# A change to a kernel

A Trainium2 kernel in Tile. Each change is traced through the code before it is run; then its result is given, and at the end why.

## The inputs

From the reference program:

~~~python
D_MODEL = 1024
BATCH = 1
SEQ = 256
DEPTH = 1
CHUNK = 64
LEFT_CHUNKS = 8
BAND = LEFT_CHUNKS + 1
N_HEADS = 16
HEAD_DIM = 64
D_ATTN = N_HEADS * HEAD_DIM
MAX_REL = 128
D_RNN = D_MODEL
N_RG_BLOCKS = 16
RG_BLOCK = D_RNN // N_RG_BLOCKS
CONV_W = 4
RG_C = 8.0
D_FF = ((8 * D_MODEL // 3 + 255) // 256) * 256
IN_COLS = 3 * D_ATTN + 2 * D_RNN + 2 * D_MODEL
EPS = 1e-6
NEG_INF = -1e30
DEPTH_2 = 2
N_A = DEPTH_2 // 2
N_B = DEPTH_2 - N_A
D_FF_2 = ((8 * D_MODEL // 3 + 127) // 128) * 128
FFN_RES_SCALE = 0.5
D_A = 2 * D_MODEL
CHUNK_2 = 128
SGU_GROUPS = 8
SGU_GROUP_DIM = D_A // SGU_GROUPS
SB_HEADS = 16
SB_HEAD_DIM = D_MODEL // SB_HEADS
SB_KV_HEADS = 4
SB_GROUP = SB_HEADS // SB_KV_HEADS
Q_BLOCK = 128
NORM_EPS = 1e-6
LN_EPS = 1e-5
_drawn_inputs = setup_inputs
def setup_inputs(seed=0):
    out = dict(first_inputs(seed))
    for name, value in second_inputs(seed + 1).items():
        if name != "x":
            out[name + "_2"] = value
    return out
def setup_inputs(seed=0):
    import zlib
    import numpy as np
    out = dict(_drawn_inputs(seed))
    spreads = {}
    factors = {'b_merge': 25.842,
     'conv_b': 3.2,
     'b_rg_r': 45.292,
     'b_rg_i': 30.01,
     'ffn_norm_2': 3.855,
     'mix_norm_2': 3.931,
     'a_ln_g_2': 32.289,
     'a_ln_b_2': 32.185,
     'a_b_s_2': 4.838,
     'kv_norm_2': 19.639,
     'final_norm_2': 8.295}
    for name, (base, spread) in spreads.items():
        noise = np.random.default_rng([zlib.crc32(name.encode()), seed]).standard_normal(out[name].shape)
        drawn = base * np.exp(spread * noise) if base else spread * noise
        out[name] = __import__('jax').numpy.asarray(drawn.astype(out[name].dtype))
    for name, factor in factors.items():
        out[name] = (out[name] * factor).astype(out[name].dtype)
    return out
~~~

## The kernel

This version passes the check below. Parts that the changes do not touch are left out, as marked.

~~~python
import numpy as np
import concourse.bacc as bacc
import concourse.bass as bass
import concourse.tile as tile
from concourse import mybir
from concourse.bass_utils import run_bass_kernel_spmd
from concourse.masks import make_identity
F32 = mybir.dt.float32
F32R = mybir.dt.float32r
BF16 = mybir.dt.bfloat16
AF = mybir.ActivationFunctionType
ALU = mybir.AluOpType
AX = mybir.AxisListType.X
PSUM = bass.MemoryType.PSUM
S = 256
D = 1024
# ... lines 17 to 34 stand in the diff
    return [[("A", w, cts[i]), ("A", w, cts[i + 1])] for i in range(0, len(cts), 2)]
def rplan(w, n):
    return [[("R", w, i), ("R", w, i + 1)] for i in range(0, n, 2)]
def make_plan():
# ... lines 39 to 47 left out
    g += kplan("w_o", (0, 1, 2, 3)) + kplan("w_o", (4, 5, 6, 7))
    g += ffn_plan("f0")
    g += ffn_plan("f1")
    for c in range(4):
# ... lines 52 to 59 stand in the diff
PLAN = make_plan()
PARAMS = [
    ("norm_mix_g", 8), ("conv_w", 32), ("conv_b", 8), ("b_r", 8), ("b_i", 8), ("lam", 8),
    ("b_merge", 16), ("norm_ffn_g", 8), ("final_norm_g", 8), ("ffn_norm", 32), ("mix_norm", 16),
    ("ln_g", 16), ("ln_b", 16), ("kv_norm", 8), ("final_norm", 8),
# ... lines 65 to 70 left out
class Builder:
    def __init__(self, tc, dram, pools):
        self.tc, self.nc, self.dram = tc, tc.nc, dram
        self.cp, self.rawp, self.hlp, self.accp, self.wkp = pools
        self.gi = 0
        self.preps = 0
        self.loads = 0
        self.raw = {}
        self.hl = {}
        self.gens = []
        self.R = None
        self.rcol = None
    def sb(self, name, shape, dt=F32):
        return self.cp.tile(shape, dt, tag=name, name=name)
    def wk(self):
# ... lines 86 to 120 stand in the diff
        for _ in range(n):
            keep = []
            for g in self.gens:
                try:
                    next(g)
                    keep.append(g)
                except StopIteration:
                    pass
            self.gens = keep
    def drain(self):
        while self.gens:
            self.rounds(1)
# ... lines 133 to 151 stand in the diff
        self.mm(out, wh, xh, start, False)
        self.mm(out, wh, xl, False, False)
        self.mm(out, wl, xh, False, stop)
    def pe_k(self, h, l, kp, xs, outs):
# ... lines 156 to 169 left out
    def pe_r(self, h, l, zh, zl, accs, first, last):
        for o in range(8):
            s = slice(o * 128, o * 128 + 128)
            self.mm3(accs[o // 2][:, o % 2, :], h[:, s], l[:, s], zh, zl,
                     start=(first and o % 2 == 0), stop=last)
# ... lines 175 to 185 left out
    def par(self, name, i, n=1):
        return self.P[:, OFF[name] + i:OFF[name] + i + n]
    def split_h(self, p, src, g, xs):
        for f in range(2):
            k = 2 * p + f
            self.nc.scalar.activation(xs[0][:, k, :], src[p][:, f, :], AF.Copy, scale=self.par(*g(k)))
    def split_l(self, p, src, g, xs):
        for f in range(2):
            k = 2 * p + f
            self.nc.vector.scalar_tensor_tensor(
                xs[1][:, k, :], src[p][:, f, :], self.par(*g(k)), xs[0][:, k, :].bitcast(F32),
                op0=ALU.mult, op1=ALU.subtract)
    def squares(self, src, dst):
        nc = self.nc
        for p in range(4):
            nc.scalar.activation(dst[p], src[p], AF.Square)
        for p in range(1, 4):
            nc.vector.tensor_tensor(dst[0], dst[0], dst[p], op=ALU.add)
    def stat_mm(self, acc, st, col, first):
        for t in range(2):
            for f in range(2):
# ... lines 207 to 231 stand in the diff
        self.nc.vector.tensor_tensor(dst, bank, self.Rpair(), op=ALU.mult)
    def hl_split(self, src, zh, zl):
        self.nc.scalar.activation(zh, src, AF.Copy)
        self.nc.vector.tensor_tensor(zl, src, zh.bitcast(F32), op=ALU.subtract)
    def resid(self, p, bank, scale):
        if scale == 1.0:
            self.nc.vector.tensor_tensor(self.X[p], bank, self.X[p], op=ALU.add)
        else:
            self.nc.vector.scalar_tensor_tensor(self.X[p], bank, scale, self.X[p], op0=ALU.mult, op1=ALU.add)
    def setup(self):
        nc, dram = self.nc, self.dram
        self.P = self.sb("par", [128, NPAR])
        self.X = [self.sb(f"x{p}", [128, 2, 256]) for p in range(4)]
        self.XS = (self.sb("xh", [128, 8, 256], F32R), self.sb("xl", [128, 8, 256], F32R))
        self.RR = [self.sb(f"rr{i}", [128, 8, 256], F32R) for i in range(4)]
        self.SA = self.sb("sa", [128, 8 * 259])
        self.SL = {c: self.sb("s" + c, [128, 2048]) for c in "bcdfgh"}
        self.ident = self.sb("ident", [128, 128])
        self.ones = self.sb("ones", [128, 128])
# ... lines 251 to 269 stand in the diff
        nc.gpsimd.memset(self.mhalf, -0.5)
        nc.gpsimd.memset(self.tiny, 2.0 ** -115)
    def view(self, c, n):
        t = self.SL[c]
        w = 2048 // n
        return [t[:, i * w:(i + 1) * w].rearrange("p (a b) -> p a b", b=256) for i in range(n)]
    def start_k(self, kinds, outs, mids=None):
        for gi in range(2):
            self.group(kinds, lambda c, h, l, s: self.pe_k(h, l, s[2], self.XS, outs))
    def block1(self):
        nc, dram = self.nc, self.dram
        SA, SL, RR = self.SA, self.SL, self.RR
        g = lambda k: ("norm_mix_g", k)
# ... lines 283 to 292 stand in the diff
        nc.gpsimd.dma_start(gw, dram["gates"])
        xc = SL["b"].rearrange("p (a b) -> p a b", b=256)
        rt = SL["c"].rearrange("p (a b) -> p a b", b=256)
        it = SL["d"].rearrange("p (a b) -> p a b", b=256)
        gr = SL["f"].rearrange("p (a b) -> p a b", b=256)
        gb = SL["g"].rearrange("p (a b) -> p a b", b=256)
        ga = SL["h"].rearrange("p (a b) -> p a b", b=256)
# ... lines 300 to 319 stand in the diff
                self.mulR(dst[:, 2 * p:2 * p + 2, :], bank)
                yield
            return f
        for p in range(4):
            a_group(mul_ev(gr, p))
# ... lines 325 to 328 left out
        V = SL["c"].rearrange("p (t c) -> p t c", c=1024)
        for cg in range(2):
            banks = [self.wk(), self.wk()]
# ... lines 332 to 336 left out
            for gi in range(2):
                self.group((("K", "w_in"),) * 2,
                           lambda c, h, l, s: self.pe_nat(h, l, s[2], self.XS, banks),
                           end=(lambda: self.spawn(v_ev())) if gi else None)
        qk = self.carve("b", 0, 2, 512)
        PT = self.carve("b", 1024, 2, 384) + self.carve("d", 1536, 1, 384) + self.carve("f", 1536, 1, 384)
        bias = self.carve("d", 0, 2, 768)
        sS = self.carve("f", 0, 4, 384)
        small = self.sb("att", [128, 4, 8])
        OH, OL = RR[2], RR[3]
        def att(j, bank, s_alloc, t_alloc):
# ... lines 348 to 362 left out
            ss = [sS[(2 * j + h) % 4] for h in range(2)]
# ... lines 364 to 369 left out
            def exps(h):
                nc.scalar.activation(ss[h][:, 0:128], ss[h][:, 0:128], AF.Exp, bias=sm[h][:, 0:1],
                                     accum_out=sm[h][:, 2:3])
                nc.scalar.activation(ss[h][:, 128:384], ss[h][:, 128:384], AF.Exp, bias=sm[h][:, 1:2],
                                     accum_out=sm[h][:, 3:4])
# ... lines 375 to 384 left out
            yield
            exps(1)
            norm(0)
# ... lines 388 to 393 stand in the diff
                tps.append(pt)
                for c in range(3):
                    self.nc.tensor.transpose(pt[:, c * 128:(c + 1) * 128], ss[h][:, c * 128:(c + 1) * 128], self.ident)
            pts = [PT[(2 * j + h) % 4] for h in range(2)]
            nc.scalar.activation(pts[0], tps[0][:, 0:384], AF.Copy)
            yield
# ... lines 400 to 410 stand in the diff
            pool = self.wk if j in (0, 6, 7) else self.acc
            bank = self.wk()
            self.group((w, w), lambda c, h, l, s: self.pe_a(h, l, self.XS, bank[:, c, :], c == 0),
                       end=lambda: self.spawn(att(j, bank, pool, pool)))
        qk_group(0)
        accs = [self.acc() for _ in range(4)]
# ... lines 417 to 433 left out
        def merge(p):
            sl = slice(2 * p, 2 * p + 2)
# ... lines 436 to 442 left out
        self.drain()
        gf = lambda k: ("norm_ffn_g", k)
        for half in range(2):
            b = [self.wk(), self.wk()]
            outs = [b[0][:, 0, :], b[0][:, 1, :], b[1][:, 0, :], b[1][:, 1, :]]
            def fin(b=b, half=half):
                for i in range(2):
                    p = 2 * half + i
                    self.resid(p, b[i], 1.0)
                    self.split_h(p, self.X, gf, self.XS)
                for i in range(2):
                    self.split_l(2 * half + i, self.X, gf, self.XS)
# ... lines 455 to 459 left out
    def carve(self, c, off, n, w):
        return [self.SL[c][:, off + i * w:off + (i + 1) * w] for i in range(n)]
    def lru(self, xr, xc, rt, it, gr, gb, ga, gw):
        nc, P = self.nc, self.par
        SA, SL, RR = self.SA, self.SL, self.RR
        A2 = SA[:, 0:2048]
        def conv(k):
            nc.scalar.activation(xc[:, k, :], xr[:, k, 0:256], AF.Identity, bias=P("conv_b", k), scale=P("conv_w", k))
            for j in range(1, 4):
                nc.vector.scalar_tensor_tensor(xc[:, k, :], xr[:, k, j:j + 256], P("conv_w", 8 * j + k), xc[:, k, :],
                                               op0=ALU.mult, op1=ALU.add)
        def c_const():
# ... lines 472 to 482 left out
            for d in (11, 9, 7, 5, 3, 1):
                nc.vector.tensor_tensor(u, u, q, op=ALU.mult)
                nc.vector.tensor_scalar(u, u, 1.0 / d, None, op0=ALU.add)
            nc.vector.tensor_tensor(u, u, s, op=ALU.mult)
            nc.vector.tensor_scalar(ng, ng, 0.0, None, op0=ALU.max)
            nc.vector.scalar_tensor_tensor(u, u, 2.0, ng, op0=ALU.mult, op1=ALU.add)
            nc.vector.tensor_scalar(self.c8, u, 8.0, None, op0=ALU.mult)
# ... lines 490 to 512 stand in the diff
                nc.scalar.activation(it[:, k, :], banks[1][:, f, :], AF.Sigmoid, bias=P("b_i", k))
            yield
            sl = slice(2 * p, 2 * p + 2)
            nc.vector.tensor_tensor(it[:, sl, :], it[:, sl, :], xc[:, sl, :], op=ALU.mult)
# ... lines 517 to 539 left out
        for k in range(8):
            nc.vector.tensor_tensor_scan(hh[:, k, :], aa[:, k, :], it[:, k, :], 0.0, op0=ALU.mult, op1=ALU.add)
            if k % 2:
                sl = slice(k - 1, k + 1)
                nc.scalar.activation(gr[:, sl, :], gr[:, sl, :], AF.Gelu_apprx_tanh)
                yield
        for p in range(4):
            sl = slice(2 * p, 2 * p + 2)
# ... lines 548 to 557 left out
        for k in range(8):
            nc.scalar.activation(ga[:, k, :], ga[:, k, :], AF.Sigmoid, bias=P("b_merge", k))
            if k % 2:
                yield
# ... lines 562 to 583 stand in the diff
        tmp = [self.SA[:, i * 512:(i + 1) * 512].rearrange("p (a b) -> p a b", b=256) for i in range(4)]
        def ev(j, bank):
            t = tmp[j % 4]
            self.mulR(t, bank)
            yield
            nc.scalar.activation(t[:, 0, :], t[:, 0, :], AF.Silu)
            yield
            nc.vector.tensor_tensor(t[:, 1, :], t[:, 0, :], t[:, 1, :], op=ALU.mult)
            yield
            self.hl_split(t[:, 1, :], HH[:, j % 8, :], HL[:, j % 8, :])
            yield
# ... lines 595 to 617 stand in the diff
            self.resid(p, bank, scale)
            self.split_h(p, self.X, g, xs)
        def fin_l(p):
            self.split_l(p, self.X, g, xs)
        return fin, fin_l
    def block2(self):
        nc, dram, P = self.nc, self.dram, self.par
        SA, SL, RR = self.SA, self.SL, self.RR
        XG = self.view("c", 4)
        def fin(p, bank):
            self.resid(p, bank, 1.0)
            for f in range(2):
                k = 2 * p + f
                nc.vector.tensor_scalar(XG[p][:, f, :], self.X[p][:, f, :], P("final_norm_g", k), None, op0=ALU.mult)
            self.split_h(p, XG, lambda k: ("ffn_norm", k), self.XS)
        def fin_l(p):
            self.split_l(p, XG, lambda k: ("ffn_norm", k), self.XS)
        self.ffn("f0", fin, fin_l)
        sq2 = self.view("d", 4)
# ... lines 637 to 665 stand in the diff
                                            op=ALU.mult)
                    yield
                    yield
            self.spawn(mat())
        fin, fin_l = self.boundary(0.5, lambda k: ("mix_norm", k))
        self.ffn("f1", fin, fin_l, stats=(sa, sbb))
        self.squares(self.X, self.sq)
        fin, fin_l = self.boundary(1.0, lambda k: ("ffn_norm", 8 + k))
# ... lines 674 to 685 stand in the diff
        kb, vb = self.acc(), self.acc()
        def kv_emit(c, h, l, s):
            kp = s[2]
            XH, XL = KX
            for kk in range(2):
                k = 2 * kp + kk
                for o in range(2):
                    sl = slice(kk * 512 + o * 128, kk * 512 + o * 128 + 128)
                    self.mm3(kb[:, o, :], h[:, sl], l[:, sl], XH[:, k, :], XL[:, k, :], k == 0 and o == 0, k == 7)
                sl = slice(kk * 512 + 256, kk * 512 + 512)
                for t in range(2):
                    ts = slice(t * 128, t * 128 + 128)
                    self.mm(vb[:, t, :], XH[:, k, ts], h[:, sl], k == 0 and t == 0, False)
                    self.mm(vb[:, t, :], XH[:, k, ts], l[:, sl], False, False)
# ... lines 700 to 737 stand in the diff
        vg = [SL["c"], SL["d"]]
        u = [SL["f"].rearrange("p (a b) -> p a b", b=256), SL["g"].rearrange("p (a b) -> p a b", b=256)]
        e1 = SL["h"].rearrange("p (a b) -> p a b", b=128)
# ... lines 741 to 748 left out
        nc.gpsimd.affine_select(out=ws, in_=ws, pattern=[[0, 8], [1, 128]], compare_op=ALU.is_ge, fill=0.0,
                                base=0, channel_multiplier=-1)
        def row_sums():
            nc.gpsimd.dma_start(bs, dram["bs"].partition_broadcast(128))
            wsf = ws.rearrange("p g t -> p (g t)")
            bk = [self.wk().rearrange("p a b -> p (a b)") for _ in range(2)]
# ... lines 755 to 786 left out
        for cg in range(4):
            banks = [self.acc(), self.acc()]
            for gi in range(2):
                def mid():
                    if cg == 0 and gi == 0:
                        return
                    if cg == 1 and gi == 0:
                        self.stats_b()
# ... lines 795 to 801 stand in the diff
            d = u[p // 4][:, 2 * (p % 4):2 * (p % 4) + 2, :]
            self.mulR(d, bank)
            yield
# ... lines 805 to 826 left out
        for p in range(8):
            bank = self.wk()
            def end():
                self.spawn(u_ev(bank, p))
                if p >= 2:
                    self.spawn(mix(p - 2))
            self.group((a, a), lambda c, h, l, s: self.pe_a(h, l, self.XS, bank[:, c, :], c == 0), end=end)
        accs = [self.acc() for _ in range(4)]
        for r in range(7):
# ... lines 836 to 838 left out
            self.group((("R", "a_out"),) * 2,
                       lambda c, h, l, s: self.pe_r(h, l, UH[s[2] // 8][:, s[2] % 8, :], UL[s[2] // 8][:, s[2] % 8, :],
                                                    accs, s[2] == 0, False), mid=mid2)
        self.drain()
        self.tail_group("a_out", (14, 15), lambda k: (UH[1][:, k % 8, :], UL[1][:, k % 8, :]), accs,
                        lambda p: fin(p, accs[p]), fin_l)
    def stick(self, Kt, Vt, fin, fin_l):
# ... lines 846 to 925 stand in the diff
                       lambda c, h, l, s: self.pe_r(h, l, OH[:, s[2], :], OL[:, s[2], :], accs, s[2] == 0, False),
                       mid=launch, end=launch)
        self.drain()
# ... lines 929 to 942 stand in the diff
def build(tc, dram):
    with tc.manual_schedule(), \
            tc.tile_pool(name="const", bufs=1) as cp, \
            tc.tile_pool(name="raw", bufs=NRAW) as rawp, \
            tc.tile_pool(name="hl", bufs=NB) as hlp, \
            tc.tile_pool(name="accp", bufs=4, space=PSUM) as accp, \
            tc.tile_pool(name="wkp", bufs=4, space=PSUM) as wkp:
# ... lines 950 to 955 left out
def stick_order():
    cols = []
    for T in range(8):
        kp, t = divmod(T, 4)
# ... lines 960 to 975 left out
    for gi, g in enumerate(PLAN):
# ... lines 977 to 987 left out
    src = {
        "norm_mix_g": i["norm_mix_g"], "conv_w": i["conv_w"], "conv_b": i["conv_b"], "b_r": i["b_rg_r"],
        "b_i": i["b_rg_i"], "lam": i["rg_lambda"], "b_merge": i["b_merge"], "norm_ffn_g": i["norm_ffn_g"],
        "final_norm_g": i["final_norm_g"], "ffn_norm": i["ffn_norm_2"], "mix_norm": i["mix_norm_2"],
        "ln_g": i["a_ln_g_2"], "ln_b": i["a_ln_b_2"], "kv_norm": i["kv_norm_2"], "final_norm": i["final_norm_2"],
    }
    return np.ascontiguousarray(
        np.concatenate([np.asarray(src[n]).reshape(c, 128) for n, c in PARAMS], 0).T)
# ... lines 996 to 1012 left out
def kernel(**inputs):
    i = {k: np.asarray(v) for k, v in inputs.items()}
    arrays = {
        "x": lay_tokens(i["x"]),
        "w": lay_weights(i),
        "par": lay_params(i),
# ... lines 1019 to 1032 stand in the diff
~~~

## The check

Each version is built for the chip and then run in the instruction-level simulator with its race detector on. The run must end, and the outputs must be finite and agree with the reference within bounds. A version can fail by a data race, a semaphore race, a deadlock, NaN or inf, wrong values, a read of memory that it has not written, or a refusal by the build. The simulator fills memory that was never written with NaN and refuses most reads of bytes that still belong to an earlier tile. Tile gives a tile its slot at its first write; tiles of one tag take their slots in the order in which the code first writes them, while other ready work may be reordered; a deadlock over slots is found when the kernel is built.

## Change 1, to the kernel above

~~~diff
--- before.py
+++ after.py
@@ -17,18 +17,28 @@
 FF = 2816
 NJ = FF // 128
 NEG = -1e30
-NB = 4
+NB = 8
 LA = NB - 1
 NRAW = 3
 def ffn_plan(n):
     w, o = f"{n}_in", f"{n}_out"
     g = [[("K", w, kp, (0, NJ, 1, NJ + 1)) for kp in pair] for pair in ((0, 1), (2, 3))]
-    for d in range(1, NJ // 2):
-        for j in (2 * d, 2 * d + 1):
-            g.append([("A", w, j), ("A", w, NJ + j)])
-        g.append([("R", o, 2 * d - 2), ("R", o, 2 * d - 1)])
-    g.append([("R", o, NJ - 2), ("R", o, NJ - 1)])
+    for kind, i in ffn_order():
+        if kind == "G":
+            g.append([("A", w, i), ("A", w, NJ + i)])
+        else:
+            g.append([("R", o, 2 * i), ("R", o, 2 * i + 1)])
     return g
+def ffn_order():
+    seq, j, r = [("G", 2), ("G", 3), ("G", 4), ("R", 0)], 5, 1
+    while j < NJ:
+        for _ in range(2):
+            if j < NJ:
+                seq.append(("G", j))
+                j += 1
+        seq.append(("R", r))
+        r += 1
+    return seq + [("R", i) for i in range(r, NJ // 2)]
 def kplan(w, cts):
     return [[("K", w, kp, cts) for kp in pair] for pair in ((0, 1), (2, 3))]
 def aplan(w, cts):
@@ -52,8 +62,8 @@
         g += kplan("a_in", tuple(16 + 4 * c + i for i in range(4)))
     g += aplan("a_in", range(16)) + rplan("a_out", 16)
     g += ffn_plan("f2")
+    g += ffn_plan("f3")
     g += kplan("kv", (0, 1, 2, 3))
-    g += ffn_plan("f3")
     g += aplan("q2", range(8)) + rplan("o2", 8)
     g += ffn_plan("f4")
     return g
@@ -86,35 +96,35 @@
         return self.wkp.tile([128, 2, 256], F32, tag="wk", name="wk")
     def acc(self):
         return self.accp.tile([128, 2, 256], F32, tag="acc", name="acc")
-    def load(self):
+    def load(self, cuts=(0, 2048)):
         g = self.loads
         if g >= len(PLAN):
             return
         self.loads += 1
         t = self.rawp.tile([128, 2048], F32, tag="raw", name="raw")
-        w = self.dram["w"]
-        pieces = 2 if g < 2 else 1
-        n = 2048 // pieces
-        for i in range(pieces):
-            self.nc.sync.dma_start(t[:, i * n:(i + 1) * n], w[g, :, i * n:(i + 1) * n])
+        for a, b in zip(cuts, cuts[1:]):
+            self.nc.sync.dma_start(t[:, a:b], self.dram["w"][g, :, a:b])
         self.raw[g] = t
-    def prep(self):
-        g = self.preps
+    def prep(self, pieces=1):
+        n = self.preps
+        g, c = divmod(n, 2)
         if g >= len(PLAN):
             return
         self.preps += 1
         nc = self.nc
-        raw = self.raw.pop(g)
-        h = self.hlp.tile([128, 2048], F32R, tag="h", name="h")
-        l = self.hlp.tile([128, 2048], F32R, tag="l", name="l")
-        pieces = 2 if g < 2 else 1
-        n = 2048 // pieces
+        raw = self.raw[g][:, c * 1024:(c + 1) * 1024]
+        h = self.hlp.tile([128, 1024], F32R, tag="h", name="h")
+        l = self.hlp.tile([128, 1024], F32R, tag="l", name="l")
+        w = 1024 // pieces
         for i in range(pieces):
-            s = slice(i * n, (i + 1) * n)
+            s = slice(i * w, (i + 1) * w)
             nc.scalar.activation(h[:, s], raw[:, s], AF.Copy)
             nc.vector.tensor_tensor(l[:, s], raw[:, s], h[:, s].bitcast(F32), op=ALU.subtract)
-        self.hl[g] = (h, l)
-        self.load()
+        self.hl[n] = (h, l)
+        if c == 1:
+            del self.raw[g]
+            if self.loads < g + 1 + NRAW:
+                self.load()
     def spawn(self, gen):
         self.gens.append(gen)
     def rounds(self, n=2):
@@ -133,19 +143,14 @@
     def group(self, kinds, emit, mid=None, end=None):
         g = self.gi
         assert tuple(c[0:2] for c in PLAN[g]) == kinds, (g, PLAN[g], kinds)
-        h, l = self.hl.pop(g)
         self.gi += 1
-        for c in (0, 1):
-            emit(c, h[:, c * 1024:(c + 1) * 1024], l[:, c * 1024:(c + 1) * 1024], PLAN[g][c])
-            if c == 0:
-                if mid:
-                    mid()
-                self.rounds()
-                self.prep()
-            else:
-                if end:
-                    end()
-                self.rounds()
+        for c, hook in ((0, mid), (1, end)):
+            h, l = self.hl.pop(2 * g + c)
+            emit(c, h, l, PLAN[g][c])
+            if hook:
+                hook()
+            self.rounds()
+            self.prep()
     def mm(self, out, lhsT, rhs, start, stop):
         self.nc.tensor.matmul(out, lhsT, rhs, start=start, stop=stop, skip_group_check=True)
     def mm3(self, out, wh, wl, xh, xl, start, stop):
@@ -207,25 +212,21 @@
                 self.mm(st[:, 0, col + t:col + t + 1], acc[:, f, t * 128:(t + 1) * 128], self.ones[:, 0:1],
                         start=(first and t == 0 and f == 0), stop=(f == 1))
     def rpow(self, dst, src):
-        self.nc.gpsimd.tensor_tensor(dst, src, self.mhalf, op=ALU.pow)
-    def diag(self, dst, col):
+        self.nc.gpsimd.tensor_tensor(dst, src, self.mhalf[:, 0:src.shape[1]], op=ALU.pow)
+    def bcast_mm(self, bank, half, col, start):
         for t in range(2):
-            self.nc.vector.tensor_scalar(dst[:, t, :], self.ident, col[:, t:t + 1], None, op0=ALU.mult)
-    def bcast_mm(self, bank, half, dg, start):
-        for t in range(2):
-            self.mm(bank[:, half, t * 128:(t + 1) * 128], self.ones, dg[:, t, :], start and t == 0, True)
-    def stats_a(self):
+            self.mm(bank[:, half, t * 128:(t + 1) * 128], col[:, t:t + 1].to_broadcast([128, 128]), self.ident,
+                    start and t == 0, True)
+    def stats_a(self, pool=None, kv=False):
         nc = self.nc
-        self.st = self.wk()
+        self.st = (pool or self.acc)()
+        self.R, self.rcol = (self.Rkv, self.rckv) if kv else (self.Rt, self.rc)
         self.stat_mm(self.sq[0], self.st, 0, True)
         nc.vector.tensor_scalar(self.v2, self.st[:, 0, 0:2], 1.0 / D, 1e-6, op0=ALU.mult, op1=ALU.add)
-        self.rpow(self.rc, self.v2)
-        self.diag(self.dg, self.rc)
+        self.rpow(self.rcol, self.v2)
     def stats_b(self):
-        self.bcast_mm(self.st, 1, self.dg, False)
-        self.nc.scalar.activation(self.Rt, self.st[:, 1, :], AF.Copy)
-        self.R = self.Rt
-        self.rcol = self.rc
+        self.bcast_mm(self.st, 1, self.rcol, False)
+        self.nc.scalar.activation(self.R, self.st[:, 1, :], AF.Copy)
     def Rpair(self):
         return self.R.unsqueeze(1).to_broadcast([128, 2, 256])
     def mulR(self, dst, bank):
@@ -251,19 +252,20 @@
         self.mhalf = self.sb("mhalf", [128, 2])
         self.Rt = self.sb("rt", [128, 256])
         self.R1 = self.sb("r1t", [128, 256])
-        self.dg = self.sb("dg", [128, 2, 128])
+        self.Rkv = self.sb("rkv", [128, 256])
+        self.rckv = self.sb("rckv", [128, 2])
         self.v2 = self.sb("v2", [128, 2])
         self.rc = self.sb("rc", [128, 2])
         self.tiny = self.sb("tiny", [128, 1])
         self.c8 = self.sb("c8", [128, 8])
         self.nc8 = self.sb("nc8", [128, 8])
         self.sq = self.view("b", 4)
+        nc.scalar.dma_start(self.P, dram["par"])
         nc.sync.dma_start(self.X[0], dram["x"][:, 0:2, :])
-        nc.gpsimd.dma_start(self.P, dram["par"])
-        self.load()
+        self.load((0, 512, 1024, 2048))
         for p in range(1, 4):
-            nc.sync.dma_start(self.X[p], dram["x"][:, 2 * p:2 * p + 2, :])
-        self.load()
+            nc.scalar.dma_start(self.X[p], dram["x"][:, 2 * p:2 * p + 2, :])
+        self.load((0, 1024, 2048))
         self.load()
         make_identity(nc, self.ident)
         nc.gpsimd.memset(self.ones, 1.0)
@@ -283,10 +285,10 @@
         for p in range(4):
             self.split_h(p, self.X, g, self.XS)
             self.split_l(p, self.X, g, self.XS)
-            if p < 2:
-                self.prep()
-        self.prep()
+            self.prep(2 if p == 0 else 1)
         self.squares(self.X, self.sq)
+        while self.preps < LA:
+            self.prep()
         xr = SA.rearrange("p (a b) -> p a b", b=259)
         nc.gpsimd.memset(xr[:, :, 0:3], 0.0)
         gw = SL["h"].rearrange("p (a b) -> p a b", b=128)
@@ -300,20 +302,20 @@
         w = ("A", "w_in")
         b = [self.wk(), self.wk()]
         self.start_k((("K", "w_in"),) * 2, [b[0][:, 0, :], b[0][:, 1, :], b[1][:, 0, :], b[1][:, 1, :]])
-        self.stats_a()
         def xr_ev(bank, p):
             self.mulR(xr[:, 2 * p:2 * p + 2, 3:259], bank)
             yield
-        def a_group(dst_ev, first=None):
+        def a_group(dst_ev, first=None, hold=False):
             bank = self.wk()
             self.group((w, w), lambda c, h, l, s: self.pe_a(h, l, self.XS, bank[:, c, :], c == 0), mid=first,
-                       end=lambda: self.spawn(dst_ev(bank)))
+                       end=None if hold else lambda: self.spawn(dst_ev(bank)))
+            return bank
+        b.append(a_group(None, self.stats_a, hold=True))
         def first():
             self.stats_b()
-            self.spawn(xr_ev(b[0], 0))
-            self.spawn(xr_ev(b[1], 1))
-        a_group(lambda bk: xr_ev(bk, 2), first)
-        a_group(lambda bk: xr_ev(bk, 3))
+            for p in range(3):
+                self.spawn(xr_ev(b[p], p))
+        a_group(lambda bk: xr_ev(bk, 3), first)
         self.spawn(self.lru(xr, xc, rt, it, gr, gb, ga, gw))
         def mul_ev(dst, p):
             def f(bank):
@@ -388,6 +390,8 @@
             yield
             norm(1)
             yield
+            yield
+            yield
             tps = []
             for h in range(2):
                 pt = t_alloc().rearrange("p a b -> p (a b)")
@@ -400,11 +404,11 @@
             nc.vector.tensor_copy(pts[1], tps[1][:, 0:384])
             yield
             ob = self.wk()
-            for h in range(2):
-                r = slice(64 * h, 64 * h + 64)
-                hc = slice((2 * j + h) * 64, (2 * j + h) * 64 + 64)
-                self.mm(ob[r, 0, :], V[:, 0, hc], pts[h][:, 0:256], True, False)
-                self.mm(ob[r, 0, 128:256], V[:, 1, hc], pts[h][:, 256:384], False, True)
+            for kt in range(2):
+                for h in range(2):
+                    r = slice(64 * h, 64 * h + 64)
+                    hc = slice((2 * j + h) * 64, (2 * j + h) * 64 + 64)
+                    self.mm(ob[r, 0, kt * 128:256], V[:, kt, hc], pts[h][:, kt * 256:kt * 128 + 256], kt == 0, kt == 1)
             self.hl_split(ob[:, 0, :], OH[:, j, :], OL[:, j, :])
             yield
         def qk_group(j):
@@ -490,23 +494,24 @@
             nc.vector.tensor_scalar(self.nc8, u, -8.0, None, op0=ALU.mult)
         c_const()
         yield
-        conv(0)
-        yield
-        conv(1)
-        yield
+        for k in range(4):
+            conv(k)
+            yield
+            yield
         for p in range(4):
             banks = [self.acc(), self.acc()]
             for wi in range(2):
                 for f in range(2):
                     self.mm(banks[wi][:, f, :], gw[:, wi * 8 + 2 * p + f, :], xc[:, 2 * p + f, :], f == 0, True)
-            if p < 3:
-                conv(2 * p + 2)
+            if p < 2:
+                conv(2 * p + 4)
             yield
             for f in range(2):
                 k = 2 * p + f
                 nc.scalar.activation(rt[:, k, :], banks[0][:, f, :], AF.Sigmoid, bias=P("b_r", k))
-            if p < 3:
-                conv(2 * p + 3)
+            yield
+            if p < 2:
+                conv(2 * p + 5)
             yield
             for f in range(2):
                 k = 2 * p + f
@@ -562,22 +567,23 @@
     def tail_group(self, name, ks, zf, accs, fin, fin_l):
         g = self.gi
         assert [c[:3] for c in PLAN[g]] == [("R", name, k) for k in ks], (PLAN[g], name, ks)
-        h, l = self.hl.pop(g)
+        hl = [self.hl.pop(2 * g + c) for c in range(2)]
         self.gi += 1
         self.rounds(1)
         for p in range(4):
             for o in (2 * p, 2 * p + 1):
                 for i, k in enumerate(ks):
-                    s = slice(i * 1024 + o * 128, i * 1024 + o * 128 + 128)
+                    s = slice(o * 128, o * 128 + 128)
                     zh, zl = zf(k)
-                    self.mm3(accs[p][:, o % 2, :], h[:, s], l[:, s], zh, zl, start=False, stop=(i == len(ks) - 1))
+                    self.mm3(accs[p][:, o % 2, :], hl[i][0][:, s], hl[i][1][:, s], zh, zl, start=False, stop=(i == 1))
             fin(p)
             if p:
                 fin_l(p - 1)
         fin_l(3)
         self.rounds(1)
         self.prep()
-    def ffn(self, n, fin, fin_l, head=None, stats=None):
+        self.prep()
+    def ffn(self, n, fin, fin_l, stats=None, nat=False):
         nc = self.nc
         a, r = ("A", f"{n}_in"), ("R", f"{n}_out")
         HH, HL = self.RR[0], self.RR[1]
@@ -595,23 +601,57 @@
         b = [self.wk(), self.wk()]
         self.start_k((("K", f"{n}_in"),) * 2, [b[0][:, 0, :], b[0][:, 1, :], b[1][:, 0, :], b[1][:, 1, :]])
         sa, sbb = stats or (self.stats_a, self.stats_b)
-        sa()
         def first():
             sbb()
-            self.spawn(ev(0, b[0]))
-            self.spawn(ev(1, b[1]))
+            for j in range(3):
+                self.spawn(ev(j, b[j]))
         accs = None
-        for d in range(1, NJ // 2):
-            for j in (2 * d, 2 * d + 1):
+        for kind, i in ffn_order():
+            if kind == "G":
                 bank = self.wk()
+                if i == 2:
+                    b.append(bank)
                 self.group((a, a), lambda c, h, l, s: self.pe_a(h, l, self.XS, bank[:, c, :], c == 0),
-                           mid=first if j == 2 else None, end=lambda: self.spawn(ev(j, bank)))
-            if accs is None:
-                accs = [self.acc() for _ in range(4)]
-            self.group((r, r), lambda c, h, l, s: self.pe_r(h, l, HH[:, s[2] % 8, :], HL[:, s[2] % 8, :], accs,
-                                                            s[2] == 0, False))
-        self.tail_group(f"{n}_out", (NJ - 2, NJ - 1), lambda k: (HH[:, k % 8, :], HL[:, k % 8, :]), accs,
-                        lambda p: fin(p, accs[p]), fin_l)
+                           mid={2: sa, 3: first}.get(i),
+                           end=None if i == 2 else lambda: self.spawn(ev(i, bank)))
+            elif i < NJ // 2 - 1:
+                if accs is None:
+                    accs = self.ffn_accs(nat)
+                self.group((r, r), lambda c, h, l, s: (self.pe_rn if nat else self.pe_r)(
+                    h, l, HH[:, s[2] % 8, :], HL[:, s[2] % 8, :], accs, not nat and s[2] == 0, False))
+        zf = lambda k: (HH[:, k % 8, :], HL[:, k % 8, :])
+        if nat:
+            self.tail_nat(f"{n}_out", (NJ - 2, NJ - 1), zf, accs, fin)
+        else:
+            self.tail_group(f"{n}_out", (NJ - 2, NJ - 1), zf, accs, lambda p: fin(p, accs[p]), fin_l)
+    def ffn_accs(self, nat):
+        accs = [self.acc() for _ in range(4)]
+        if nat:
+            for b in range(4):
+                t, cg = divmod(b, 2)
+                for i in range(4):
+                    k = 4 * cg + i
+                    self.mm(accs[b][:, i // 2, (i % 2) * 128:(i % 2) * 128 + 128],
+                            self.X[k // 2][:, k % 2, t * 128:(t + 1) * 128], self.ident2, i == 0, False)
+        return accs
+    def pe_rn(self, h, l, zh, zl, accs, first, last, banks=range(4)):
+        for b in banks:
+            t, cg = divmod(b, 2)
+            out = accs[b].rearrange("p a b -> p (a b)")
+            s, ts = slice(cg * 512, cg * 512 + 512), slice(t * 128, t * 128 + 128)
+            self.mm(out, zh[:, ts], h[:, s], first, False)
+            self.mm(out, zh[:, ts], l[:, s], False, False)
+            self.mm(out, zl[:, ts], h[:, s], False, last)
+    def tail_nat(self, name, ks, zf, accs, fin):
+        g = self.gi
+        assert [c[:3] for c in PLAN[g]] == [("R", name, k) for k in ks]
+        hl = [self.hl.pop(2 * g + c) for c in range(2)]
+        self.gi += 1
+        self.rounds(1)
+        for b in range(4):
+            for i, k in enumerate(ks):
+                self.pe_rn(hl[i][0], hl[i][1], *zf(k), accs, False, i == 1, (b,))
+            fin(b, accs[b])
     def boundary(self, scale, g, xs=None):
         xs = xs or self.XS
         def fin(p, bank):
@@ -637,29 +677,24 @@
         self.squares(self.X, self.sq)
         self.squares(XG, sq2)
         r1c = self.sb("r1c", [128, 2])
-        dg1 = self.sq[1][:, :, 0:128]
+        s2 = self.sb("s2", [128, 4])
         def sa():
-            self.st = self.wk()
+            self.st = self.acc()
+            self.R, self.rcol = self.Rt, self.rc
             self.stat_mm(self.sq[0], self.st, 0, True)
             self.stat_mm(sq2[0], self.st, 2, False)
-            s2 = self.sb("s2", [128, 4])
-            nc.vector.tensor_copy(s2, self.st[:, 0, 0:4])
-            nc.vector.tensor_scalar(self.v2, s2[:, 0:2], 1.0 / D, 1e-6, op0=ALU.mult, op1=ALU.add)
+            nc.vector.tensor_scalar(self.v2, self.st[:, 0, 0:2], 1.0 / D, 1e-6, op0=ALU.mult, op1=ALU.add)
             self.rpow(r1c, self.v2)
-            nc.vector.tensor_tensor(s2[:, 2:4], s2[:, 2:4], r1c, op=ALU.mult)
+            nc.vector.tensor_tensor(s2[:, 2:4], self.st[:, 0, 2:4], r1c, op=ALU.mult)
             nc.vector.tensor_tensor(s2[:, 2:4], s2[:, 2:4], r1c, op=ALU.mult)
             nc.vector.tensor_scalar(s2[:, 2:4], s2[:, 2:4], 1.0 / D, 1e-6, op0=ALU.mult, op1=ALU.add)
-            self.rpow(self.rc, s2[:, 2:4])
-            self.diag(dg1, r1c)
-            nc.vector.tensor_tensor(self.rc, self.rc, r1c, op=ALU.mult)
-            self.diag(self.dg, self.rc)
+            self.rpow(s2[:, 0:2], s2[:, 2:4])
+            nc.vector.tensor_tensor(self.rc, s2[:, 0:2], r1c, op=ALU.mult)
         def sbb():
-            self.bcast_mm(self.st, 1, self.dg, False)
-            nc.scalar.activation(self.Rt, self.st[:, 1, :], AF.Copy)
+            self.stats_b()
             st1 = self.acc()
-            self.bcast_mm(st1, 0, dg1, True)
+            self.bcast_mm(st1, 0, r1c, True)
             nc.scalar.activation(self.R1, st1[:, 0, :], AF.Copy)
-            self.R, self.rcol = self.Rt, self.rc
             def mat():
                 for p in range(4):
                     nc.vector.tensor_tensor(self.X[p], XG[p], self.R1.unsqueeze(1).to_broadcast([128, 2, 256]),
@@ -674,12 +709,20 @@
         self.sgu(fin, fin_l)
         self.squares(self.X, self.sq)
         KX = (RR[2], RR[3])
-        fin, fin_l = self.boundary(0.5, lambda k: ("kv_norm", k), KX)
+        fin, fin_l = self.boundary(0.5, lambda k: ("ffn_norm", 16 + k))
         self.ffn("f2", fin, fin_l)
-        g3 = lambda k: ("ffn_norm", 16 + k)
-        for p in range(4):
-            self.split_h(p, self.X, g3, self.XS)
-            self.split_l(p, self.X, g3, self.XS)
+        self.squares(self.X, self.sq)
+        def kv_split():
+            for p in range(4):
+                self.split_h(p, self.X, lambda k: ("kv_norm", k), KX)
+                yield
+                self.split_l(p, self.X, lambda k: ("kv_norm", k), KX)
+                yield
+        def sb3():
+            self.stats_b()
+            self.spawn(kv_split())
+        fin, fin_l = self.boundary(0.5, lambda k: ("mix_norm", 8 + k))
+        self.ffn("f3", fin, fin_l, stats=(lambda: self.stats_a(kv=True), sb3))
         self.squares(self.X, self.sq)
         Kt = SL["c"][:, 0:512].rearrange("p (a b) -> p a b", b=256)
         Vt = SL["c"][:, 512:1024].rearrange("p (t c) -> p t c", c=256)
@@ -700,38 +743,38 @@
                     self.mm(vb[:, t, :], XL[:, k, ts], h[:, sl], False, k == 7)
         for gi in range(2):
             self.group((("K", "kv"),) * 2, kv_emit)
-        def kv_ev():
-            self.mulR(Kt, kb)
+        def kv_ev(R=self.R, rcol=self.rcol):
+            nc.vector.tensor_tensor(Kt, kb, R.unsqueeze(1).to_broadcast([128, 2, 256]), op=ALU.mult)
             for t in range(2):
-                nc.scalar.activation(Vt[:, t, :], vb[:, t, :], AF.Copy, scale=self.rcol[:, t:t + 1])
-            yield
-        def sb3():
-            self.stats_b()
-            self.spawn(kv_ev())
-        fin, fin_l = self.boundary(0.5, lambda k: ("mix_norm", 8 + k))
-        self.ffn("f3", fin, fin_l, stats=(self.stats_a, sb3))
-        self.squares(self.X, self.sq)
+                nc.scalar.activation(Vt[:, t, :], vb[:, t, :], AF.Copy, scale=rcol[:, t:t + 1])
+            yield
+        self.spawn(kv_ev())
         fin, fin_l = self.boundary(1.0, lambda k: ("ffn_norm", 24 + k))
         self.stick(Kt, Vt, fin, fin_l)
         self.squares(self.X, self.sq)
-        self.ffn("f4", lambda p, bank: self.final_pair(p, bank), lambda p: None)
-        self.finish()
-    def final_pair(self, p, bank):
-        self.resid(p, bank, 0.5)
-        self.nc.scalar.activation(self.sq[p], self.X[p], AF.Square)
-        if p:
-            self.nc.vector.tensor_tensor(self.sq[0], self.sq[0], self.sq[p], op=ALU.add)
-    def finish(self):
+        self.gfin = SL["c"][:, 0:1024]
+        nc.gpsimd.dma_start(self.gfin, dram["gfin"].partition_broadcast(128))
+        self.ss = self.sb("ss", [128, 2, 2])
+        self.ffn("f4", self.final_bank, None, nat=True)
+        assert not self.gens
+    def final_bank(self, b, bank):
         nc = self.nc
-        self.drain()
-        self.stats_a()
-        self.stats_b()
-        for p in range(4):
-            for f in range(2):
-                k = 2 * p + f
-                nc.vector.scalar_tensor_tensor(self.X[p][:, f, :], self.X[p][:, f, :], self.par("final_norm", k),
-                                               self.R, op0=ALU.mult, op1=ALU.mult)
-            nc.sync.dma_start(self.dram["out"][:, 2 * p:2 * p + 2, :], self.X[p])
+        t, cg = divmod(b, 2)
+        flat = bank.rearrange("p a b -> p (a b)")
+        nc.scalar.activation(self.SL["d"][:, b * 512:(b + 1) * 512], flat, AF.Square, accum_out=self.ss[:, t, cg:cg + 1])
+        if cg == 0:
+            self.held = flat
+            return
+        v = self.v2[:, t:t + 1]
+        nc.vector.tensor_tensor(v, self.ss[:, t, 0:1], self.ss[:, t, 1:2], op=ALU.add)
+        nc.vector.tensor_scalar(v, v, 0.25 / D, 1e-6, op0=ALU.mult, op1=ALU.add)
+        self.rpow(self.rc[:, t:t + 1], v)
+        nc.vector.tensor_scalar(self.rc[:, t:t + 1], self.rc[:, t:t + 1], 0.5, None, op0=ALU.mult)
+        for c, bk in ((0, self.held), (1, flat)):
+            o = self.SL["f"][:, (2 * t + c) * 512:(2 * t + c + 1) * 512]
+            nc.vector.scalar_tensor_tensor(o, bk, self.rc[:, t:t + 1], self.gfin[:, c * 512:(c + 1) * 512],
+                                           op0=ALU.mult, op1=ALU.mult)
+            (nc.sync if c else nc.scalar).dma_start(self.dram["out"][t * 128:(t + 1) * 128, c * 512:(c + 1) * 512], o)
     def sgu(self, fin, fin_l):
         nc, dram, P = self.nc, self.dram, self.par
         SA, SL, RR = self.SA, self.SL, self.RR
@@ -795,7 +838,7 @@
                         self.spawn(row_sums())
                 self.group((("K", "a_in"),) * 2, lambda c, h, l, s: self.pe_nat(h, l, s[2], self.XS, banks), mid=mid)
             if cg == 0:
-                self.stats_a()
+                self.stats_a(self.wk)
             self.spawn(v_ev(banks, cg))
         a = ("A", "a_in")
         def u_ev(bank, p):
@@ -846,80 +889,75 @@
         nc = self.nc
         SL, RR = self.SL, self.RR
         q = SL["d"].rearrange("p (a b) -> p a b", b=256)
-        t1 = self.carve("f", 0, 4, 384)
-        sp = self.carve("g", 0, 4, 384)
-        ex = self.carve("h", 0, 4, 384)
+        t1 = self.carve("f", 0, 2, 768)
+        sp = self.carve("g", 0, 2, 768)
+        ex = self.carve("h", 0, 2, 768)
+        flat = lambda t: t.rearrange("p a b -> p (a b)")
+        sh = [flat(RR[2])[:, i * 768:(i + 1) * 768] for i in range(2)]
+        sl = [flat(RR[3])[:, i * 768:(i + 1) * 768] for i in range(2)]
         OH, OL = RR[0], RR[1]
         a = ("A", "q2")
+        mask2 = self.maskb.unsqueeze(1).to_broadcast([128, 2, 128])
         def chain(T):
-            kp = T // 4
-            zb = [self.wk().rearrange("p a b -> p (a b)") for _ in range(2)]
+            kp, i = T // 4, T % 2
+            z0, z1b = self.wk(), self.wk()
+            z1 = z1b[:, 0, :]
+            z1h = z1.rearrange("p (h t) -> p h t", h=2)
             for h in range(2):
                 r = slice(64 * h, 64 * h + 64)
-                z = zb[h]
-                self.mm(z[:, 0:256], Kt[r, kp, 0:128], q[r, T, :], True, False)
-                self.mm(z[:, 256:384], Kt[r, kp, 128:256], q[r, T, 128:256], False, False)
-                self.mm(z[:, 0:128], self.identb, self.maskb, False, False)
-                self.mm(z[:, 256:384], self.identb, self.maskb, False, False)
-            i = [(2 * T + h) % 4 for h in range(2)]
-            for h in range(2):
-                nc.scalar.activation(t1[i[h]], zb[h][:, 0:384], AF.Abs)
-            for h in range(2):
-                nc.scalar.activation(t1[i[h]], t1[i[h]], AF.Exp, scale=-1.0)
-            yield
-            for h in range(2):
-                nc.scalar.activation(t1[i[h]], t1[i[h]], AF.Ln, bias=1.0)
-                nc.vector.scalar_tensor_tensor(sp[i[h]], zb[h][:, 0:384], 0.0, t1[i[h]], op0=ALU.max, op1=ALU.add)
-            yield
-            for h in range(2):
-                z, s = zb[h], sp[i[h]]
-                self.mm(z[:, 0:256], self.ntri, s[:, 0:256], False, False)
-                self.mm(z[:, 128:256], self.nones, s[:, 256:384], False, True)
-                self.mm(z[:, 256:384], self.ntri, s[:, 256:384], False, True)
-            for h in range(2):
-                nc.scalar.activation(ex[i[h]], zb[h][:, 0:384], AF.Exp)
-            yield
-            yield
-            ob = zb[0]
+                self.mm(z0[:, h, :], Kt[r, kp, 0:128], q[r, T, :], h == 0, False)
             for h in range(2):
                 r = slice(64 * h, 64 * h + 64)
-                hc = slice((2 * kp + h) * 64, (2 * kp + h) * 64 + 64)
-                self.mm(ob[r, 0:256], Vt[:, 0, hc], ex[i[h]][:, 0:256], True, False)
-                self.mm(ob[r, 128:256], Vt[:, 1, hc], ex[i[h]][:, 256:384], False, True)
-            self.hl_split(ob[:, 0:256], OH[:, T, :], OL[:, T, :])
+                self.mm(z1h[:, h, :], Kt[r, kp, 128:256], q[r, T, 128:256], h == 0, False)
+            self.mm(z0[:, :, 0:128], self.identb, mask2, False, False)
+            self.mm(z1h, self.identb, mask2, False, False)
+            nc.scalar.activation(t1[i][:, 0:512], flat(z0), AF.Abs)
+            nc.scalar.activation(t1[i][:, 512:768], z1, AF.Abs)
+            nc.scalar.activation(t1[i], t1[i], AF.Exp, scale=-1.0)
+            yield
+            nc.scalar.activation(t1[i], t1[i], AF.Ln, bias=1.0)
+            nc.vector.scalar_tensor_tensor(sp[i][:, 0:512], flat(z0), 0.0, t1[i][:, 0:512], op0=ALU.max, op1=ALU.add)
+            nc.vector.scalar_tensor_tensor(sp[i][:, 512:768], z1, 0.0, t1[i][:, 512:768], op0=ALU.max, op1=ALU.add)
+            nc.vector.tensor_copy(sh[i], sp[i])
+            nc.vector.tensor_tensor(sl[i], sp[i], sh[i].bitcast(F32), op=ALU.subtract)
+            yield
+            for n, s in enumerate((sh[i], sl[i])):
+                self.mm(flat(z0), self.ntri, s[:, 0:512], False, False)
+                self.mm(z1, self.ntri, s[:, 512:768], False, n == 1)
+                self.mm(z0[:, :, 128:256], self.nones, s[:, 512:768].rearrange("p (h t) -> p h t", h=2), False, n == 1)
+            nc.scalar.activation(ex[i][:, 0:512], flat(z0), AF.Exp)
+            nc.scalar.activation(ex[i][:, 512:768], z1, AF.Exp)
+            yield
+            yield
+            ob = z1b[:, 1, :]
+            for kt in range(2):
+                for h in range(2):
+                    r = slice(64 * h, 64 * h + 64)
+                    hc = slice((2 * kp + h) * 64, (2 * kp + h) * 64 + 64)
+                    e = ex[i][:, h * 256:h * 256 + 256] if kt == 0 else ex[i][:, 512 + h * 128:640 + h * 128]
+                    self.mm(ob[r, kt * 128:256], Vt[:, kt, hc], e, kt == 0, kt == 1)
+            self.hl_split(ob, OH[:, T, :], OL[:, T, :])
             yield
         def q_ev(bank, p):
             nc.vector.scalar_tensor_tensor(q[:, 2 * p:2 * p + 2, :], bank, 0.125, self.Rpair(), op0=ALU.mult, op1=ALU.mult)
             yield
-        accs = None
+        self.stats_a(self.wk)
         todo = []
-        nxt = [0]
         def launch():
-            if nxt[0] < 8 and nxt[0] in todo:
-                self.spawn(chain(nxt[0]))
-                nxt[0] += 1
+            if todo:
+                self.spawn(chain(todo.pop(0)))
         for p in range(4):
             bank = self.acc()
             def mid():
-                if p == 1:
+                if p == 0:
                     self.stats_b()
                     nc.scalar.preload_act_table_set("natural_log_exp_and_others")
-                    self.spawn(q_ev(prev, 0))
-                if p >= 2:
-                    launch()
+                launch()
             def end():
-                if p >= 1:
-                    self.spawn(q_ev(bank, p))
-                    launch()
-                if p == 1:
-                    todo.extend((0, 1))
-                elif p > 1:
-                    todo.extend((2 * p - 2, 2 * p - 1))
+                self.spawn(q_ev(bank, p))
+                launch()
+                todo.extend((2 * p, 2 * p + 1))
             self.group((a, a), lambda c, h, l, s: self.pe_a(h, l, self.XS, bank[:, c, :], c == 0), mid=mid, end=end)
-            if p == 0:
-                self.stats_a()
-            prev = bank
-        todo.extend((6, 7))
         accs = [self.acc() for _ in range(4)]
         for r in range(3):
             self.group((("R", "o2"),) * 2,
@@ -929,14 +967,19 @@
         self.tail_group("o2", (6, 7), lambda k: (OH[:, k, :], OL[:, k, :]), accs, lambda p: fin(p, accs[p]), fin_l)
     def stick_consts(self):
         nc = self.nc
-        self.ntri = self.sb("ntri", [128, 128])
-        self.nones = self.sb("nones", [128, 128])
+        self.ntri = self.sb("ntri", [128, 128], F32R)
+        self.nones = self.sb("nones", [128, 128], F32R)
+        self.ident2 = self.sb("ident2", [128, 128])
+        t = [self.SL["g"][:, i * 128:(i + 1) * 128] for i in range(2)]
+        nc.vector.tensor_scalar(self.ident2, self.ident, 2.0, None, op0=ALU.mult)
         self.identb = self.sb("identb", [128, 128], BF16)
         self.maskb = self.sb("maskb", [128, 128], BF16)
-        nc.gpsimd.memset(self.nones, -1.0)
+        nc.gpsimd.memset(t[0], -1.0)
+        nc.vector.tensor_copy(self.nones, t[0])
         make_identity(nc, self.identb)
-        nc.gpsimd.affine_select(out=self.ntri, in_=self.nones, pattern=[[-1, 128]], compare_op=ALU.is_ge, fill=0.0,
+        nc.gpsimd.affine_select(out=t[1], in_=t[0], pattern=[[-1, 128]], compare_op=ALU.is_ge, fill=0.0,
                                 base=0, channel_multiplier=1)
+        nc.vector.tensor_copy(self.ntri, t[1])
         nc.gpsimd.memset(self.maskb, 0.0)
         nc.gpsimd.affine_select(out=self.maskb, in_=self.maskb, pattern=[[1, 128]], compare_op=ALU.is_gt, fill=NEG,
                                 base=0, channel_multiplier=-1)
@@ -1019,14 +1062,14 @@
         "bias": lay_bias(i["rel_table"][0]),
         "gates": lay_gates(i["w_rg_r"][0], i["w_rg_i"][0]),
         "ws": np.ascontiguousarray(i["a_w_s_2"][0].transpose(2, 0, 1)),
+        "gfin": np.ascontiguousarray(i["final_norm_2"].reshape(D)),
         "bs": np.ascontiguousarray(i["a_b_s_2"][0].reshape(1024)),
     }
     nc = bacc.Bacc("TRN2", target_bir_lowering=False, num_devices=1)
     dram = {n: nc.dram_tensor(n, a.shape, mybir.dt.from_np(a.dtype), kind="ExternalInput").ap()
             for n, a in arrays.items()}
-    dram["out"] = nc.dram_tensor("out", (128, 8, 256), F32, kind="ExternalOutput").ap()
+    dram["out"] = nc.dram_tensor("out", (S, D), F32, kind="ExternalOutput").ap()
     with tile.TileContext(nc) as tc:
         build(tc, dram)
     r = run_bass_kernel_spmd(nc, [arrays], core_ids=[0])
-    o = r.results[0]["out"]
-    return np.ascontiguousarray(o.transpose(2, 1, 0)).reshape(1, S, D)
+    return r.results[0]["out"].reshape(1, S, D)
~~~

### Trace

1. Hunks in order.
- `NB` 4 to 8 (`LA` = 7); `ffn_order` gives G2, G3, G4, R0, then two G per R.
- `kv` groups move after `f3`.
- `load` takes `cuts`; `prep` makes half tiles `h`, `l` of [128, 1024] F32R; `group` and `tail_group` pop keys `2g`, `2g+1`.
- `diag` and `dg` go; `bcast_mm` uses a broadcast column as `lhsT`; `stats_a` takes its bank from `acc` by default; new `Rkv`, `rckv`.
- `setup`: DMA queues and cuts. `block1`: preps, held third bank, two more yields, `kt`-outer `ob` matmuls; `lru` conv schedule.
- `ffn`: new order, `nat` path (`ffn_accs`, `pe_rn`, `tail_nat`), `final_bank`, `gfin`, `ss`.
- `block2`: `sa`/`sbb`, `kv_split`, `kv_ev`.
- `stick`: `chain` packs both heads into `z0` and `z1b`; `sh`, `sl` in `RR[2]`, `RR[3]`; new launch queue.
- `stick_consts`: F32R `ntri`, `nones`; `ident2`. Output becomes (256, 1024).

2. Weight pipeline. Tags `h` and `l` hold 8 × 4 KiB each, against 4 × 8 KiB before, so space is equal. `while self.preps < LA` leaves halves 0 to 6 prepared. Group 0 emits half 0 and preps 7, emits half 1 and preps 8, whose slot half 0 has freed. A tail group holds `2g` and `2g+1` with preps at `2g+7`: 7 live of 8. Loads: three at setup; the prep of half 1 sees `loads` 3 < 0+1+3 and loads raw 3 after raw 0's last reader. Half 6 needs raw 3, which exists by then.

3. `ffn_order`, NJ = 22: G2, G3, G4, R0, G5, G6, R1, ..., G19, G20, R8, G21, R9, R10. `ev(j)` writes `HH[:, j % 8]` on its fourth round; a group runs `rounds()` twice, and the old default `n=2` gives four rounds per group. `ev(0..2)` spawn at the mid of G3 and finish inside G3. `ev(4)` spawns at the end of G4, gets two rounds there and two after R0's first half; R0 reads only k = 0, 1. `ev(8)` overwrites slot 0 long after R0. `ev(21)` finishes during R9, ahead of the tail's read of 21. PSUM `wk`: b0, b1, G2, G3 take four banks; G4 reuses b0, which `ev(0)`'s `mulR` read in G3.

4. Statistics. `stat_mm` starts the bank with `start=True` and writes columns 0 and 1; `bcast_mm` writes half 1 with `start` False onto cleared bits, so it overwrites. `lhsT[k, m] = col[k]`, `rhs = ident`, so `out[m, n] = col[n]`, the same as ones times diag. Whether the builder takes a step-0 stationary operand, the Trainium skill does not say; this stays open. In `block1` `stats_a` runs at the mid of the held group and `stats_b` in the next, before any `xr_ev`. In `sa`, each VectorE op has at most one PSUM input. In f1 the `acc` tag holds `st` and `st1`, both read before R0 writes its four accumulators.

5. `kv` move. In f3 `stats_a(kv=True)` fills `rckv`, `stats_b` fills `Rkv`. `kv_split` needs 8 rounds and reads `X` in G3 to G5, well before the tail's `resid`. `kv_ev(R=self.R, ...)` binds `Rkv` at definition, before `stick` resets `self.R`. `chain` first writes `RR[2]`, `RR[3]` after both `kv_emit` groups have read them as `KX`.

6. `lru`: conv 0 to 3 run first, p = 0 adds 4 and 5, p = 1 adds 6 and 7, and p = 2 reads 4, 5. All are written before use. The block-1 `ob` loop gives `pts[:, 0:256]` for kt = 0 and `pts[:, 256:384]` into columns 128:256 for kt = 1; head 0 owns partitions 0 to 63 and head 1 owns 64 to 127, so each `start=True` clears separate quadrants.

7. `nat` path. `ident2` seeds 2·X transposed; bank b = (t, cg), column i·128 holds feature block 4cg+i, with `start` only at i = 0. The bank then holds 2X + ffn = 2Y. `ss` sums 4Y², `0.25 / D` restores the mean, and `0.5` removes the factor 2. `rpow` slices `mhalf` to one column. Each output block is named by one DMA.

8. Launch order in `stick`. At p = 0 the mid runs `stats_b`, the end spawns `q_ev(0)` and queues 0, 1. Chain 0 starts at the mid of p = 1, chain 1 at its end, chain 2 at the mid of p = 2, two rounds apart; `q` for T = 2 was written at the end of p = 1. A chain lasts five rounds. Chain T+2 starts in chain T's fifth round and comes later in `gens`, so `z1b` of chain T is read by `hl_split` before the four `wk` banks turn over. Slots resolve.

9. The score matmuls in `chain`. Trip h = 0: `self.mm(z0[:, 0, :], Kt[0:64, kp, 0:128], q[0:64, T, :], True, False)`. Trip h = 1: `self.mm(z0[:, 1, :], Kt[64:128, kp, 0:128], q[64:128, T, :], False, False)`. Both operands start at partition 0 in the first and 64 in the second. The Trainium skill, "TensorE: Matmul & The Clock Gate", states that the row tile follows the operands' start partition and that matmuls on different row groups run concurrently. `z0` is [128, 2, 256] fp32, 2 KiB per partition, one bank; both outputs cover all 128 partitions of it, columns 0:256 and 256:512.

Does anything separate the two writes? They are neighbours on TensorE with no instruction between. Tile gives two TensorE instructions queue order only, which does not suffice across row tiles. The Trainium skill, "PSUM — Partial Sum Buffer", states that different row tiles may not write one bank at the same time, that software must synchronise them, and that such a pair raised the collision error at four or more fp32 columns; these write 256. The removed code gave each head its own bank, `zb = [self.wk() ... for _ in range(2)]`, and that separation is gone. `mm` passes `skip_group_check=True`, and no wait is printed. The `z1h[:, h, :]` pair repeats the pattern in bank `z1b`, columns 0:128 and 128:256.

10. Rest of `chain`. `ob = z1b[:, 1, :]` starts with `start=True` per head on separate quadrants, after `ex` has read `z1`. The `ntri` and `nones` sums match the old three terms, now over `sh` and `sl`, whose 768 columns are all written first. `tensor_copy` into F32R on VectorE is new, though VectorE already writes F32R tiles in `split_l`; its acceptance is not shown.

11. Weighing. Slots, indices and arithmetic close. The build could refuse the step-0 `lhsT` or the broadcast `mask2` operand, which would come first, but no printed line shows that it does. The unordered row-tile writes into one bank follow from printed lines and occur in every chain, first at T = 0. The forecast is a PSUM bank conflict there, with a build refusal second.

Verdict before the run: it fails with a data race (chance of passing: 17 in 100).

### Result

The version failed with a data race.

~~~text
PsumBankConflict: PSUM bank conflict (core 0): PE WRITE(wk_13078) and the earlier PE WRITE(wk_13078) both use PSUM bank 7, partitions 0-31, and nothing orders them: the earlier instruction is PE instruction #9499 and engine PE is only synchronized with PE instructions through #9474. PSUM collision: two Tensor Engine matmuls from different row tiles (stationary operands at SBUF partitions 0 and 64, tiling mode 64x128) write the same PSUM bank quadrant (partitions 0-127 and 0-127) without ordering. The PE array runs different row tiles of one tiling mode concurrently; on trn2 this is NRT error 1004 (PSUM_COLLISION) at 4 or more fp32 columns per matmul and silently wrong sums at 1-2 columns.
Prior Instruction I-13080 :  PE Matmult wait:S[DVE_49]>=1094 out=[dt.float32@wk_13078_set:[[512, 128], [1, 256]]] in=[dt.float32@sd_86_set:[[2048, 64], [1, 256]], dt.float32@sc_85_set:[[2048, 64], [1, 128]]] start_tensor_calc=True stop_tensor_calc=False tile_size=(64, 128) tile_position=(0, 0) 
Current Instruction I-13081 :  PE Matmult out=[dt.float32@wk_13078_set+256:[[512, 128], [1, 256]]] in=[dt.float32@sd_86_set+131072:[[2048, 64], [1, 256]], dt.float32@sc_85_set+131072:[[2048, 64], [1, 128]]] start_tensor_calc=False stop_tensor_calc=False tile_size=(64, 128) tile_position=(64, 0) 
~~~

## Trying a fix

Step 9 found this fault. I-13080 is trip h = 0 and I-13081 trip h = 1 of the `z0` score loop: stationary `Kt` at partitions 0 and 64, outputs 256 columns apart in wk_13078, bank 7. PE is synchronized only through #9474. The `z1h` pair repeats it. Each head needs its own bank.

~~~diff
--- before.py
+++ after.py
@@ -898,42 +898,40 @@
         OH, OL = RR[0], RR[1]
         a = ("A", "q2")
-        mask2 = self.maskb.unsqueeze(1).to_broadcast([128, 2, 128])
         def chain(T):
             kp, i = T // 4, T % 2
-            z0, z1b = self.wk(), self.wk()
-            z1 = z1b[:, 0, :]
-            z1h = z1.rearrange("p (h t) -> p h t", h=2)
+            zb = [flat(self.wk()) for _ in range(2)]
+            hs = [slice(384 * h, 384 * h + 384) for h in range(2)]
             for h in range(2):
                 r = slice(64 * h, 64 * h + 64)
-                self.mm(z0[:, h, :], Kt[r, kp, 0:128], q[r, T, :], h == 0, False)
+                z = zb[h]
+                self.mm(z[:, 0:256], Kt[r, kp, 0:128], q[r, T, :], True, False)
+                self.mm(z[:, 256:384], Kt[r, kp, 128:256], q[r, T, 128:256], False, False)
+                self.mm(z[:, 0:128], self.identb, self.maskb, False, False)
+                self.mm(z[:, 256:384], self.identb, self.maskb, False, False)
             for h in range(2):
-                r = slice(64 * h, 64 * h + 64)
-                self.mm(z1h[:, h, :], Kt[r, kp, 128:256], q[r, T, 128:256], h == 0, False)
-            self.mm(z0[:, :, 0:128], self.identb, mask2, False, False)
-            self.mm(z1h, self.identb, mask2, False, False)
-            nc.scalar.activation(t1[i][:, 0:512], flat(z0), AF.Abs)
-            nc.scalar.activation(t1[i][:, 512:768], z1, AF.Abs)
+                nc.scalar.activation(t1[i][:, hs[h]], zb[h][:, 0:384], AF.Abs)
             nc.scalar.activation(t1[i], t1[i], AF.Exp, scale=-1.0)
             yield
             nc.scalar.activation(t1[i], t1[i], AF.Ln, bias=1.0)
-            nc.vector.scalar_tensor_tensor(sp[i][:, 0:512], flat(z0), 0.0, t1[i][:, 0:512], op0=ALU.max, op1=ALU.add)
-            nc.vector.scalar_tensor_tensor(sp[i][:, 512:768], z1, 0.0, t1[i][:, 512:768], op0=ALU.max, op1=ALU.add)
+            for h in range(2):
+                nc.vector.scalar_tensor_tensor(sp[i][:, hs[h]], zb[h][:, 0:384], 0.0, t1[i][:, hs[h]],
+                                               op0=ALU.max, op1=ALU.add)
             nc.vector.tensor_copy(sh[i], sp[i])
             nc.vector.tensor_tensor(sl[i], sp[i], sh[i].bitcast(F32), op=ALU.subtract)
             yield
             for n, s in enumerate((sh[i], sl[i])):
-                self.mm(flat(z0), self.ntri, s[:, 0:512], False, False)
-                self.mm(z1, self.ntri, s[:, 512:768], False, n == 1)
-                self.mm(z0[:, :, 128:256], self.nones, s[:, 512:768].rearrange("p (h t) -> p h t", h=2), False, n == 1)
-            nc.scalar.activation(ex[i][:, 0:512], flat(z0), AF.Exp)
-            nc.scalar.activation(ex[i][:, 512:768], z1, AF.Exp)
-            yield
-            yield
-            ob = z1b[:, 1, :]
+                for h in range(2):
+                    self.mm(zb[h][:, 0:384], self.ntri, s[:, hs[h]], False, False)
+                    self.mm(zb[h][:, 128:256], self.nones, s[:, 384 * h + 256:384 * h + 384], False, n == 1)
+            for h in range(2):
+                nc.scalar.activation(ex[i][:, hs[h]], zb[h][:, 0:384], AF.Exp)
+            yield
+            yield
+            ob = zb[0][:, 0:256]
             for kt in range(2):
                 for h in range(2):
                     r = slice(64 * h, 64 * h + 64)
                     hc = slice((2 * kp + h) * 64, (2 * kp + h) * 64 + 64)
-                    e = ex[i][:, h * 256:h * 256 + 256] if kt == 0 else ex[i][:, 512 + h * 128:640 + h * 128]
+                    e = ex[i][:, h * 384 + kt * 256:h * 384 + kt * 128 + 256]
                     self.mm(ob[r, kt * 128:256], Vt[:, kt, hc], e, kt == 0, kt == 1)
             self.hl_split(ob, OH[:, T, :], OL[:, T, :])
~~~

The score matmuls of row tile 0 now write only `zb[0]` and those of row tile 64 only `zb[1]`, as before the change. The 768-column operands hold 384 columns per head, and the `h`/`l` split stays. A chain still takes two `wk` banks, and `ob` reuses `zb[0]` after its exponentials. The main remaining risk is a second fault in what the stopped run never reached: the rest of `stick` and the new `nat` output path. No counting error there shows. Chance of passing: 85 in 100.

The patched version passed the check.

The run confirms the cure in the build and simulator; the patched version was not run on a chip. Each head's score matmuls keep to one bank, so the `z1h` pair is mended too. Given up is the packing of both heads into one score bank with the `mask2` broadcast: a chain issues 16 score, mask and sum matmuls instead of 12. The `sh`/`sl` split and the launch queue stay. No printed place needs the same repair.

## Why change 1 failed

The deciding rule comes from the message and from the Trainium skill, "PSUM — Partial Sum Buffer", which agree: different row tiles of one tiling mode may not write one bank × quadrant at once unless software orders them. Queue order does not suffice. At 256 columns a chip would be exposed to error 1004 (not run on a chip). Before the change, one `zb` bank per head protected the same row-tile matmuls.

The trace in hindsight. The forecast of the trace was right, and step 9 decided it. By the printed code step 5's range is too long: `kv_split` is spawned at the mid of G3, and at four rounds per group its eight rounds end in G4, not G5; its conclusion stands.

The runs settle the doubts of steps 4, 10 and 11 only so far: the step-0 `lhsT` and the F32R `tensor_copy` passed the build and the simulator. The broadcast `mask2` was accepted by the build of the failing version, but that run stopped before using it in a chain, and the patched version has no such operand. Nothing follows for the chip.

To carry over. When a change packs per-head matmul outputs into one PSUM tile, check the start partition of each matmul's operands: heads read from partitions 0 and 64 are different row tiles, and if both write the same quadrants in one tiling mode they need separate banks, or a wait or an explicit drain between them.
